# A change to a kernel

A Trainium2 kernel in raw Bass. Each change is traced through the code before it is run; then its result is given, and at the end why.

## The inputs

From the reference program:

~~~python
D_MODEL = 1024
BATCH = 1
SEQ = 256
DEPTH = 2
MLA_HEADS = 8
MLA_NOPE = 64
MLA_ROPE = 32
MLA_V = 64
MLA_QK = MLA_NOPE + MLA_ROPE
MLA_Q_RANK = 256
MLA_KV_RANK = 128
ROPE_THETA = 10000.0
Q_BLOCK = 128
MOBA_HEADS = 8
MOBA_HEAD_DIM = 64
MOBA_W = MOBA_HEADS * MOBA_HEAD_DIM
MOBA_BLOCK = 256
MOBA_TOPK = 3
MOBA_Q_CHUNK = 16
S5_GROUP = 16
S5_GROUPS = D_MODEL // S5_GROUP
S5_STATE = 64
S5_CHUNK = 128
DT_MIN = 1e-3
DT_MAX = 1e-1
D_FF = 4 * D_MODEL
EPS = 1e-6
N_EVEN = (DEPTH + 1) // 2
N_ODD = DEPTH // 2
IN_SIZES = [MLA_Q_RANK, MLA_KV_RANK, MLA_ROPE, MOBA_W, MOBA_W, MOBA_W]
IN_COLS = sum(IN_SIZES)
IN_SPLITS = [int(v) for v in np.cumsum(IN_SIZES)[:-1]]
MIX_WIDTH = MLA_HEADS * MLA_V + MOBA_W
DEPTH_2 = 1
D_MIX = D_MODEL
CONV_CH = D_MIX // 2
CONV_GROUPS = 8
CONV_K = 3
N_HEADS = 8
N_KV_HEADS = 2
HEAD_DIM = 64
ATTN_WIDTH = N_HEADS * HEAD_DIM
KV_WIDTH = N_KV_HEADS * HEAD_DIM
IN_WIDTH = 3 * CONV_CH + ATTN_WIDTH + 2 * KV_WIDTH
WINDOW = 128
BLOCK = 128
def setup_inputs(seed=0):
    out = dict(first_inputs(seed))
    for name, value in second_inputs(seed + 1).items():
        if name != "x":
            out[name + "_2"] = value
    return out
def setup_inputs(seed=0):
    import zlib
    import numpy as np
    out = dict(_drawn_inputs(seed))
    spreads = {}
    factors = {'mix_norm_g': 5.642,
     'g_cq': 8.0,
     'g_ckv': 8.0,
     'g_qn_mla': 8.0,
     'g_kn_mla': 8.0,
     'g_qn_moba': 8.0,
     'g_kn_moba': 8.0,
     'lam_re': 64.0,
     'lam_im': 30.368,
     'log_dt': 34.544,
     'b_re': 40.392,
     'b_im': 41.152,
     'c_re': 42.0,
     'c_im': 40.736,
     'b_ada_2': 3.953,
     'norm1_g_2': 2.674,
     'q_norm_g_2': 8.0,
     'k_norm_g_2': 8.0,
     'sinks_2': 200.0,
     'rel_bias_2': 11.591,
     'conv_out_g_2': 102.439,
     'attn_out_g_2': 100.492,
     'norm2_g_2': 30.16,
     'ffn_norm_g': 4.872,
     'peer_wq_2': 3.788,
     'peer_keys_2': 3.868,
     'peer_u_2': 4.853,
     'peer_v_2': 3.876}
    for name, (base, spread) in spreads.items():
        noise = np.random.default_rng([zlib.crc32(name.encode()), seed]).standard_normal(out[name].shape)
        drawn = base * np.exp(spread * noise) if base else spread * noise
        out[name] = jnp.asarray(drawn.astype(out[name].dtype))
    for name, factor in factors.items():
        out[name] = (out[name] * factor).astype(out[name].dtype)
    return out
~~~

## The kernel

This version passes the check below. Parts that the changes do not touch are left out, as marked.

~~~python
import math
from contextlib import ExitStack
import concourse.bass as bass
from concourse import mybir
import numpy as np
ALU = mybir.AluOpType
ACT = mybir.ActivationFunctionType
AX = mybir.AxisListType
F32 = mybir.dt.float32
F32R = mybir.dt.float32r
U32 = mybir.dt.uint32
I32 = mybir.dt.int32
# ... lines 13 to 21 left out
ND = 168
# ... lines 23 to 66 left out
        event = event if isinstance(event, tuple) else (event,)
# ... lines 68 to 99 left out
def build_in(ctx, nc, T, out):
# ... lines 101 to 105 left out
    ps = [ctx.enter_context(nc.psum_tensor(f"ps{i}", [128, 512], F32)) for i in range(8)]
    signals = []
    def sem(name):
        return ctx.enter_context(nc.semaphore(name))
# ... lines 110 to 125 left out
    bank = [signal(f"bank{i}_empty", Bank) for i in range(8)]
    hi_cut = signal("weights_hi")
    ahi_cut = signal("act_hi_cut")
    squared = signal("squared")
    rooted = signal("rooted")
    copied = signal("copied")
# ... lines 132 to 161 left out
    def V(off, *dims, p0=0, p1=128):
        n = 1
        for d in dims:
            n *= d
        ap = ar[p0:p1, off:off + n]
        if len(dims) == 2:
            ap = ap.rearrange("p (a b) -> p a b", a=dims[0])
        elif len(dims) == 3:
            ap = ap.rearrange("p (a b c) -> p a b c", a=dims[0], b=dims[1])
        return ap
# ... lines 172 to 176 left out
    def pb(i, *dims):
        n = 1
        for d in dims:
            n *= d
        ap = ps[i][:, 0:n]
        if len(dims) == 2:
            ap = ap.rearrange("p (a b) -> p a b", a=dims[0])
        elif len(dims) == 3:
            ap = ap.rearrange("p (a b c) -> p a b c", a=dims[0], b=dims[1])
        return ap
# ... lines 187 to 217 left out
    DEEP = (128 * ND, OFF_HN, OFF_HN + 1024, OFF_GB + 1024)
# ... lines 219 to 264 left out
    PROJ, QM, KV, KF, OO = 0, 3904, 5440, 7488, 9024
# ... lines 266 to 270 left out
    qm = V(QM, 2, 768)
    kv = V(KV, 2, 1024)
    q4 = qm.rearrange("p t (h d) -> p t h d", h=8)
    kf4 = V(KF, 2, 8, 96)
# ... lines 275 to 279 left out
    SQ_MOBA, SQ_K, SQ_Q = (SC + 3072, SC + 3584), SC + 3072, SC + 4608
# ... lines 281 to 372 left out
    last_gate = gate_cols[:, 8:16]
# ... lines 374 to 409 left out
    X = V(0, 128, ND)
    hT5 = V(20480, 8, 256)
    QP, SCO = 28672, 24576
    hU = V(SCO, 8, ND)
    row_h = [V(SCO + 2048, 1024), V(SCO + 3072, 1024), V(22528, 1024), V(23552, 1024)]
    row_acc, row_out = row_h, V(0, 8, 256)
    ROW_FIRST = (0, 32, 64, 80, 80 + LAST_ROWS)
    ROW_SUMS = {(24, 0): (0, LAST_ROWS + 16), (48, 0): (1, LAST_ROWS + 48), (60, 0): (2, LAST_ROWS)}
    N_ROWS = ROW_FIRST[4]
    row_g, row_a = [stat(f"rows {n}", N_ROWS) for n in ("gates", "products")]
    row_at = V(OFF_SM + SML["lre"][0], 96)[:, 0:N_ROWS]
# ... lines 421 to 423 left out
    passes = [("u", p) for p in range(N_ROWS)] + [("v", p) for p in range(N_ROWS)]
# ... lines 425 to 463 left out
    def spread_steps():
        n_left, s, emptied, known, late, due, queue = 4 * (64 - N_EARLY // 2), 0, 0, N_EARLY // 2, None, [], []
        n_spread = ND // 4
# ... lines 467 to 501 left out
        yield "late", late, ND
    def sync_program(e):
        e.dma_start(V(OFF_SM, SM_FIRST), T["small"][:, 0:SM_FIRST]).then_inc(small_in, 16)
        e.wait_ge(x_in[0], 16)
        for i, (_, source, _, _) in enumerate(plan):
# ... lines 507 to 511 left out
            if i == first_v - NRAW:
                e.wait_ge(*copied["u input"])
                e.dma_start(raw(first_v), plan[first_v][1]).then_inc(raw_place(first_v)[1], 16)
            if first_v < i < first_v + NRAW:
                e.wait_ge(*mm_done["spread", ND // 4 - NRAW + i - first_v])
# ... lines 517 to 526 left out
    def tensor_program(e):
# ... lines 528 to 604 left out
        def lin_tok(name, n, banks, ready, *use, ks=range(8), order=range(8)):
            for k in ks:
# ... lines 607 to 611 left out
                for t in range(2):
                    at_t = slice(t * 128, (t + 1) * 128)
# ... lines 614 to 616 left out
        def lin_tok_by_tiles(name, n, banks, ready, *use, order, between):
            yield from lin_tok(name, n, banks, ready, *use, ks=order[:4], order=order)
            yield from between
            pieces = []
            for t in range(2):
                at_t = slice(t * 128, (t + 1) * 128)
# ... lines 623 to 674 left out
        def heads_T(src, nh, d, rows, *key):
            for b in range((nh + 3) // 4):
                bk = head_bank(*key, b)
                if b == 0:
                    e.wait_ge(*scaled["heads", rows])
                bank[bk].take(e, "heads", key, b)
                for k in range(min(4, nh - 4 * b)):
                    o = (4 * b + k) * d
                    ins = e.transpose(ps[bk][0:d, k * 128:(k + 1) * 128], src[:, o:o + d], ident)
                ins.then_inc(*turned("heads", key, b))
                yield
        def mla_prep():
# ... lines 687 to 693 left out
            for t in range(2):
                yield from heads_T(V(KF + 768 * t, 768), 8, 96, "mla k", "mla", "k", t)
            for t in range(2):
                yield from heads_T(V(QM + 768 * t, 768), 8, 96, "mla q", "mla", "q", t)
        def moba_prep():
            for which in (1, 0):
                for t in range(2):
                    yield from heads_T(moba_rows(which, t), 8, 64, ("moba", which, t), "moba", which, t)
        def attention(name, att, ready):
            def scores(u):
# ... lines 704 to 709 left out
                if c["bias"] is None:
                    if u == 0:
                        e.wait_ge(*copied["mask"])
# ... lines 713 to 724 left out
            def values(u):
# ... lines 726 to 729 left out
                for h in range(2):
                    for kb in range(nk):
                        ins = mm(ps[bk][64 * h:64 * h + 64, 0:128], c["v"][h][kb], att.p(u)[:, h * nk + kb, :],
                                 kb == 0, kb == nk - 1)
                ins.then_inc(*mm_done(name, "values", u))
            yield from att_steps(att, (0, scores), (4, turn), (6, values))
        def ready0(u):
            if u == 0:
                e.wait_ge(*bank[head_bank("mla", "q", 1, 1)]["heads", ("mla", "q", 1), 1])
            if u == 8:
                e.wait_ge(*bank[7]["heads", ("moba", 0, 1), 1])
# ... lines 741 to 754 left out
        def down_last(name, j, side):
# ... lines 756 to 762 left out
            for t in range(2):
                at_t = slice(t * 128, (t + 1) * 128)
# ... lines 765 to 778 left out
        def down(name, units, layer, ada=None, side=iter(())):
            for j in range(units // 2):
# ... lines 781 to 784 left out
                for m in range(2):
                    for hf in range(2):
# ... lines 787 to 789 left out
                        for t in range(2):
                            if j == 0 and m == 0:
                                bank[2 + 2 * t + hf].take(e, name)
                            at_t = slice(t * 128, (t + 1) * 128)
# ... lines 794 to 851 left out
        def s5(values):
# ... lines 853 to 878 left out
            def out(b):
# ... lines 880 to 885 left out
                halves = [slice(64 * g, 64 * g + 64) for g in range(2)]
# ... lines 887 to 939 left out
        def conv(ready):
            for j in range(6):
                for m in range(2):
                    yield from lin_T("w_conv", 6 + j % 2, m, ready, "conv", j)
                yield
        def window():
# ... lines 946 to 954 left out
            def ready(u):
                if u < 2:
                    e.wait_ge(*bank[head_bank("window", "q", u, 0, 0)]["heads", ("window", "q", u, 0), 0])
                    e.wait_ge(*bank[head_bank("window", "k", u, 0)]["heads", ("window", "k", u), 0])
                elif 4 <= u < 6:
                    t = u - 4
                    e.wait_ge(*bank[head_bank("window", "q", t, 1, 0)]["heads", ("window", "q", t, 1), 0])
                if u == 0:
                    e.wait_ge(*win_p["bias"])
            yield from attention("window", window_att, ready)
        def group_rms(c, at_row):
# ... lines 966 to 972 left out
            e.wait_ge(*squared["group", c])
# ... lines 974 to 1018 left out
        def u_unit(j, m):
# ... lines 1020 to 1025 left out
            elif u == U_COPY:
                e.wait_ge(*copied["u input"])
# ... lines 1028 to 1031 left out
            for k in range(8):
                ins = mm(pb(j % 2, 2, ND)[:, m, :], w[:, k, :], src[:, k, 0:ND], k == 0, k == 7)
# ... lines 1034 to 1037 left out
        def rows_of_h():
# ... lines 1039 to 1047 left out
            e.wait_ge(*copied["part input"])
# ... lines 1049 to 1060 left out
                ins.then_inc(*mm_done("rows", n))
        def row_sum(g, at, k):
            n, o = ROW_FIRST[g + 1] - ROW_FIRST[g], 2 * ND + at
            if k == 0:
                e.wait_ge(*rows_v["pass", nth["v", ROW_FIRST[g + 1] - 1]])
            mm(ps[k][:, o:o + n], row_acc[g][:, 128 * k:128 * k + 128],
               (sm("i32"), sm("i32"), part_sum, last_sum)[g], False, False)
        def row_sums(g, at):
            for k in range(8):
                row_sum(g, at, k)
        def down_T(name):
            for j in range(63):
                hi, both_parts = HQ[j % 4][0], HQB[:, j % 4]
                for m in range(2):
                    first = j == 0 and m == 0
                    if (j, m) in ROW_SUMS:
                        row_sums(*ROW_SUMS[j, m])
                    for hf in range(2):
                        h, l = chunk(name)
                        if m == 0 and hf == 0:
                            e.wait_ge(*alo_cut[name, j])
                        for b in ((0, 2, 3, 1) if first else range(4)):
                            k, cols = 4 * hf + b, slice(128 * b, 128 * b + 128)
                            if first:
                                bank[k].take(e, name)
                            mm(pb(k, 2, ND), h[:, cols], both_parts[:, m, :, 0:ND], first, False)
                            ins = mm(pb(k, 2, ND)[:, 0, :], l[:, cols], hi[:, m, 0:ND], False, False)
                        ins.then_inc(*w_used())
            down_T_last(name)
        def down_T_last(name):
            hi, both_parts = HQ[63 % 4][0], HQB[:, 63 % 4]
            e.wait_ge(*alo_cut[name, 63])
            pieces = []
            def piece(i):
                while len(pieces) <= i:
                    pieces.append(chunk(name))
                return pieces[i]
            for hf in range(2):
                for b in range(4):
                    k, cols = 4 * hf + b, slice(128 * b, 128 * b + 128)
                    for m in range(2):
                        h, l = piece(2 * m + hf)
                        mm(pb(k, 2, ND)[:, 0, :], l[:, cols], hi[:, m, 0:ND], False, False)
                        ins = mm(pb(k, 2, ND), h[:, cols], both_parts[:, m, :, 0:ND], False, m == 1)
                        if m == 0:
                            row_sum(3, 0, k)
                    ins.then_inc(*mm_done("down bank", k))
        def back_to_tokens():
            for hf in range(2):
                for t in range(2):
                    bk = 4 * hf + t
                    for k in range(4 * hf, 4 * hf + 4):
                        e.wait_ge(*bank[k]["peer_v"])
                    bank[bk].take(e, "out", t, hf)
                    for kk in range(4):
                        ins = e.transpose(ps[bk][:, 128 * kk:128 * kk + 128],
                                          row_out[:, 4 * hf + kk, 128 * t:128 * t + 128], ident)
                    ins.then_inc(*mm_done("out", t, hf))
        e.wait_ge(*filled["zeros"])
        zeros = proj[:, 0, 0:128]
        for _ in range(9):
            mm(pb(2, 4, 128)[:, 0, :], zeros, zeros, True, True)
        e.wait_ge(*got_small)
        turn_x(0, 0, lambda t: e.wait_ge(x_in[t], 16))
        turn_x(0, 1, lambda t: None)
        keep_busy(8, 2, ident)
        in_ready = x_ready(0)
        run(lin_tok("w_in0", 512, (0, 1), in_ready, "in", 0))
        e.wait_ge(*got_rest)
        side = rank_norms()
        weave(lin_tok("w_in1", 512, (2, 3), in_ready, "in", 1), side)
        run(side)
        rank_matmuls()
        side = mla_prep()
        weave(lin_tok("w_in2", 512, (6, 7), in_ready, "in", 2), side)
        weave(lin_tok("w_in3", 416, (0, 1), in_ready, "in", 3), side)
        run(side)
        steps = mixer0()
        def mixed0(k):
            e.wait_ge(*bank[4]["mixer0", 2 * k])
            e.wait_ge(*bank[5]["mixer0", 2 * k + 1])
        def turn_half():
            for _ in range(4):
                yield
            turn_x(1, 0, lambda t: e.wait_ge(*bank[t]["w_o", 0]))
            yield
        first = lin_tok("w_o", 512, (0, 1), mixed0, "w_o", 0)
        for n, _ in enumerate(steps):
            if n >= mla_moba.n + N_STAGES - 1 - 8 - N_DRAIN:
                next(first)
        run(first)
        weave(lin_tok("w_o", 512, (2, 3), mixed0, "w_o", 1), turn_half())
        ffn(0, s5_tables(), lambda: turn_x(1, 1, lambda t: e.wait_ge(*bank[2 + t]["w_o", 1])))
        values = lin_tok("w_glu", 512, (0, 1), glu_ready, "glu_values", 0, ks=range(6))
        s5(values)
        glu(values)
        ffn(1, between=lambda: turn_x(3, 1, lambda t: e.wait_ge(*glu_v["added", 1, t])))
        norm(4)
        h_ready = norm_ready(4)
        run(lin_tok("w_qkv", 512, (0, 1), h_ready, "qkv", 0))
        run(lin_tok("w_qkv", 256, (2, 3), h_ready, "qkv", 1))
        gens = {c: group_rms(c, 3072 + 256 * c if c < 4 else 9216 + 256 * c) for c in (0, 2, 4, 6)}
        side = abreast(window(), groups(gens))
        weave(conv(h_ready), side)
# ... lines 1165 to 1206 left out
    def vector_program(e):
# ... lines 1208 to 1234 left out
        def mean_square(s):
            ss = stat(f"norm{s}", 3)[:, 0:2]
            e.wait_ge(*squared["norm", s])
# ... lines 1238 to 1247 left out
        def half_mean(s, tiles):
            ss = stat(f"norm{s}", 5)[:, 2 + tiles.start:2 + tiles.stop]
            e.wait_ge(*squared["norm", s, "half"])
# ... lines 1251 to 1276 left out
        def rank_norms():
            s4 = stat("ranks", 4)
            yield
            e.wait_ge(*squared["ranks"])
# ... lines 1281 to 1296 left out
                   ALU.mult).then_inc(bank[4 + t].sem, 1)
        cosv = sm("cos").rearrange("p (t a d) -> p t a d", t=2, a=1)
        sinv = sm("sin").rearrange("p (t a d) -> p t a d", t=2, a=1)
        rtmp = [V(SC + 2048 + 256 * m, 2, 8, 16) for m in range(4)]
        def rope_parts(src, nh):
            return src[:, :, :, 0:16], src[:, :, :, 16:32], [r[:, :, 0:nh, :] for r in rtmp]
        def rope_products(src, nh, name):
            c, s = B(cosv, [128, 2, nh, 16]), B(sinv, [128, 2, nh, 16])
            x1, x2, m = rope_parts(src, nh)
            if name == "q":
                e.wait_ge(*roped["k"])
            tt(m[0], x1, c, ALU.mult)
            tt(m[1], x2, s, ALU.mult)
            tt(m[2], x1, s, ALU.mult)
            tt(m[3], x2, c, ALU.mult).then_inc(*roped(name, "products"))
        def rope_sums(src, nh, name):
            x1, x2, m = rope_parts(src, nh)
            e.wait_ge(*roped[name, "products"])
            tt(x1, m[0], m[1], ALU.subtract)
            tt(x2, m[2], m[3], ALU.add).then_inc(*roped(name))
        def heads_sum(n, d, sq_at, event):
            r = stat(f"heads {event}", n)
            e.wait_ge(*squared["heads", event])
            e.tensor_reduce(r, V(sq_at, n, d), AX.X, ALU.add).then_inc(*stats("heads_sum", event))
            e.wait_ge(*stats["heads_sum", event])
            ts(r, r, 1.0 / d, EPS, ALU.mult, ALU.add).then_inc(*stats("heads_var", event))
        def heads_scale(src, n, d, event):
            r = stat(f"heads {event}", n)
            e.wait_ge(*rooted["heads", event])
            e.reciprocal(r, r).then_inc(*stats("heads_rs", event))
            e.wait_ge(*stats["heads_rs", event])
            tt(src, src, B(r.unsqueeze(2), [128, n, d]), ALU.mult).then_inc(*scaled("heads", event))
        def scale_heads(src, n, d, sq_at, event):
            yield
            heads_sum(n, d, sq_at, event)
            yield
            heads_scale(src, n, d, event)
        def moba_heads(which, t):
            return moba_rows(which, t).rearrange("p (a b) -> p a b", a=8)
        def moba_q():
            e.wait_ge(*bank[1]["in", 0])
            rope_products(kr4, 1, "k")
            rope_sums(kr4, 1, "k")
            for t in range(2):
                heads_sum(8, 64, SQ_MOBA[t], ("moba", 0, t))
            for t in range(2):
                heads_scale(moba_heads(0, t), 8, 64, ("moba", 0, t))
        def prepare():
            e.wait_ge(*bank[5]["uq"])
            rope_products(q4[:, :, :, 64:96], 8, "q")
# ... lines 1347 to 1363 stand in the diff
            for t in range(2):
                yield
                heads_scale(moba_heads(1, t), 8, 64, ("moba", 1, t))
        def attention(name, att):
            def mask(u):
                c = att.units[u]
                K, bk = c["K"], att.bank(u)
                sv, sp, nm = att.s(u), pb(bk, 2, K), att.NM[:, u, :]
                e.wait_ge(*mm_done[name, "scores", u])
                if c["bias"] is None:
                    e.tensor_reduce(nm, sp, AX.X, ALU.max, negate=True).then_inc(*masked(name, u))
                else:
                    if u >= 5:
                        e.wait_ge(*turned[name, u - 5])
                    if u == 0:
                        e.wait_ge(*gains["sinks"])
                    for h in range(2):
                        ins = e.tensor_tensor_reduce(sv[:, h, :], sp[:, h, :], c["bias"][:, h, :], -1.0,
                                                     c["less_sink"][:, h:h + 1], ALU.add, ALU.min, nm[:, h:h + 1])
                    ins.then_inc(bank[bk].sem, 1)
                    e.wait_ge(*bank[bk][name, u])
                    tt(att.SE[:, u, :], c["sink"], nm, ALU.add).then_inc(*masked(name, u))
            def norm(u):
                sv, dn = att.s(u), att.DN[:, u, :]
                if att.units[u]["sink"] is None:
                    e.wait_ge(*bank[att.bank(u)][name, u])
                else:
                    e.wait_ge(*exped[name, u])
                    tt(dn, dn, att.SE[:, u, :], ALU.add).then_inc(*shared(name, "sum", u))
                    e.wait_ge(*shared[name, "sum", u])
                e.reciprocal(dn, dn).then_inc(*shared(name, "inverse", u))
                e.wait_ge(*shared[name, "inverse", u])
                ts(sv[:, 0, :], sv[:, 0, :], dn[:, 0:1], None, ALU.mult)
                ts(sv[:, 1, :], sv[:, 1, :], dn[:, 1:2], None, ALU.mult).then_inc(*shared(name, u))
            def probs(u):
                bk = 2 + u % 2
                if u % 2 == 0 and name == "mixer0":
                    e.wait_ge(*turned[name, u])
                    if u >= 3:
                        e.wait_ge(*mm_done[name, "values", u - 3])
                    e.tensor_copy(att.p(u), pb(bk, att.units[u]["K"] // 64, 128)).then_inc(bank[bk].sem, 1)
            def low_result(u):
                if name == "mixer0":
                    hi, lo = att.units[u]["o"]
                    e.wait_ge(*ahi_cut["mixed0", u])
                    tt(lo, ps[4 + u % 2][:, 0:128], hi.bitcast(F32), ALU.subtract).then_inc(bank[4 + u % 2].sem, 1)
            yield from att_steps(att, (1, mask), (3, norm), (5, probs), (8, low_result))
        def add_to_x(bk, t, j, event, gate=None):
            xs = xr[:, t, 512 * j:512 * (j + 1)]
# ... lines 1413 to 1463 left out
        def ada_end():
# ... lines 1465 to 1467 left out
            tt(last_gate, last_gate, sm("bgate"), ALU.add).then_inc(*ada_v("last gate"))
# ... lines 1469 to 1483 left out
        def ffn(layer, side=iter(())):
# ... lines 1485 to 1523 left out
            half_mean(after, slice(1, 2))
            norm_scale(after, 1)
        def s5_tables():
            t1, t2 = V(TA, 8, 4, 16), V(TB, 8, 4, 16)
            def product(w, r, src, pr, pi):
                q = slice(8 * r, 8 * r + 8)
# ... lines 1530 to 1557 left out
            for r in range(4):
                yield from product(0, r, c5, PCR, PCI)
                yield from product(1, r, b5, PBR, PBI)
# ... lines 1561 to 1575 left out
            def double(k):
                n = 2 ** k
                lo, up = slice(0, n), slice(n, 2 * n)
# ... lines 1579 to 1596 left out
            def double_by_halves(k):
                n = 2 ** k
                lo, up = slice(0, n), slice(n, 2 * n)
                e.wait_ge(*tab_v["turn", k - 1])
                for half in range(2):
                    rows = slice(16 * half, 16 * half + 16)
# ... lines 1603 to 1621 left out
            for k in range(1, 5):
                yield from double(k)
            yield from double_by_halves(5)
# ... lines 1625 to 1629 left out
            for jj in range(4):
                rows = slice(32 * jj, 32 * jj + 32)
# ... lines 1632 to 1637 left out
        def gelu_low(b):
            c = slice(2 * b, 2 * b + 2)
# ... lines 1640 to 1642 left out
        def s5():
# ... lines 1644 to 1668 left out
            def back(b):
                q = slice(8 * b, 8 * b + 8)
# ... lines 1671 to 1725 left out
        def conv():
            ready = None
            for j in range(6):
                for m in range(2):
                    yield from lin_T()
# ... lines 1731 to 1736 left out
        def window():
            def heads(first, n):
                return pj2[:, :, first:first + 64 * n].rearrange("p t (a b) -> p t a b", a=n)
            def scale(n, event):
                r = stat(f"heads {event}", 2 * n)
                e.wait_ge(*rooted["heads", event])
                e.reciprocal(r, r).then_inc(*stats("heads_rs", event))
                e.wait_ge(*stats["heads_rs", event])
                src = heads(0 if n == 8 else 512, n)
                tt(src, src, B(r.rearrange("p (t a) -> p t a", t=2).unsqueeze(3), [128, 2, n, 64]),
                   ALU.mult).then_inc(*scaled("heads", event))
# ... lines 1748 to 1754 left out
            scale(2, "window k")
            yield
            scale(8, "window q")
            for _ in range(5):
                yield
            yield from attention("window", window_att)
# ... lines 1761 to 1790 left out
        def pick(t):
            if t == 0:
                e.wait_ge(*pick_v["gates", 1])
            for m in range(0, 16, 2):
                if m % 4 == 0:
                    e.wait_ge(*bank[score_bank(t, m // 4)]["key_scores", t, m // 4])
                yield from top16([(scs[:, t, i, :], TVa[:, i, :], TIa[:, i, :], TMP[i % 2][:, 0:128])
# ... lines 1798 to 1815 left out
            for h in range(0, 8, 2):
                yield from top16([(CAND[:, i, :], TV[:, i, :], TI[:, i, :], TMP[i % 2][:, 0:N_PAIRS]) for i in (h, h + 1)],
# ... lines 1818 to 1836 left out
            for which, pf, row, op in ((0, PM, "starts", ALU.is_ge), (1, PJf, "iota16", ALU.is_equal)):
                if which == 1:
                    e.wait_ge(*pick_v["split_f", t])
                for q in range(2):
                    r, h4 = slice(64 * q, 64 * q + 64), slice(4 * q, 4 * q + 4)
# ... lines 1842 to 1897 left out
        def row_indices():
            for g in range(2):
                old, s = slice(64 + 32 * g, 96 + 32 * g), slice(32 * g, 32 * g + 32)
                for sg in range(4):
                    new, cols = slice(32 * sg, 32 * sg + 32), slice(32 * sg, 32 * sg + 32)
                    stt(row_a[new, s], RIA[1][old, cols], 128.0, RIA[0][old, cols], ALU.mult, ALU.add)
                    e.tensor_copy(row_g[new, s], RIA[2][old, cols])
            s, last = slice(64, 80), slice(80, N_ROWS)
# ... lines 1906 to 1930 left out
        def row_pass(n):
# ... lines 1932 to 1937 left out
            if kind == "v" and p in ROW_FIRST:
                own = slice(ROW_FIRST[g], ROW_FIRST[g + 1])
# ... lines 1940 to 2018 left out
        for t in range(2):
# ... lines 2020 to 2024 left out
            if t == 0:
                half_mean(5, slice(0, 2))
# ... lines 2027 to 2071 left out
        for k in range(8):
            e.wait_ge(*copied["row_out", k])
            stt(row_out[:, k, 0:ND], pb(k, 2, ND)[:, 0, :], last_gate[:, k:k + 1], row_out[:, k, 0:ND], ALU.mult,
# ... lines 2075 to 2081 left out
    def scalar_program(e):
        at = dict(n=0, cut=0, last=end["peer_wq"] - 1)
        def act(o, a, f, **k):
            return e.activation(o, a, f, **k)
        def copy(o, a):
            return e.activation(o, a, ACT.Copy)
# ... lines 2088 to 2100 left out
        def cut_x(s, ks):
            for k in ks:
                if k % 2 == 0:
                    e.wait_ge(*turned["x", s, k // 2])
                ins = act(HH[:, k, :].rearrange("p (t n) -> p t n", t=2), turned_x(s, k), ACT.Copy,
                          scale=x_gain(s)[:, k:k + 1])
                if k % 2 == 1:
                    ins.then_inc(*ahi_cut("x", s, k // 2))
        def square(s, t, place):
            return act(place, xr[:, t, :], ACT.Square, accum_out=stat(f"norm{s}", 3)[:, t:t + 1])
        def squares(s, ready, places):
# ... lines 2112 to 2114 left out
            ins.then_inc(*squared("norm", s))
        def root(s, t):
            st = stat(f"norm{s}", 5)
            e.wait_ge(*squared["norm", s, t])
            e.wait_ge(*stats["eps" if s < 5 and t == 0 else "norm half", s])
            act(st[:, t:t + 1], st[:, t:t + 1], ACT.Sqrt, bias=st[:, 2 + t:3 + t],
                scale=1.0 / 1024).then_inc(*rooted("norm", s, t))
        def rows_roots(s, scratch, name):
# ... lines 2123 to 2126 left out
            act(V(scratch, 1024), xr[:, 0, :], ACT.Square, accum_out=st[:, 0:1]).then_inc(*squared("norm", s, 0))
            root(s, 0)
            e.wait_ge(*bank[4][name])
            act(V(scratch + 1024, 512), xr[:, 1, 0:512], ACT.Square,
                accum_out=st[:, 3:4]).then_inc(*squared("norm", s, "half"))
            e.wait_ge(*bank[5][name])
            act(V(scratch, 512), xr[:, 1, 512:1024], ACT.Square, accum_out=st[:, 1:2]).then_inc(*squared("norm", s, 1))
            root(s, 1)
        def half_squares(s, half, t, at):
            return act(V(20480 + 512 * (2 * half + t), 512), xr[:, t, 512 * half:512 * half + 512], ACT.Square,
                       accum_out=stat(f"norm{s}", 5)[:, at + t:at + t + 1])
        def norm(s, gain, shift):
# ... lines 2139 to 2142 left out
            for k in range(8):
                if k % 2 == 0:
                    e.wait_ge(*shifted["norm", s, k])
                    copy(HH[:, k, :], hT[:, k, :]).then_inc(*ahi_cut("norm", s, k))
                    act(hT[:, k + 1, :].rearrange("p (t n) -> p t n", t=2), pb(4 + k // 2, 2, 2, 128)[:, 1],
                        ACT.Identity, bias=shift[:, k + 1:k + 2],
                        scale=gain[:, k + 1:k + 2]).then_inc(bank[4 + k // 2].sem, 1)
# ... lines 2150 to 2154 left out
        def lin_tok(done=None, begun=0, cut=0):
            for k in range(begun, 8):
                if k >= cut:
                    chunk()
                if k == 7 and done is not None:
                    done()
                yield
        def lin_T(cut=0):
            for k in range(2):
                if k >= cut:
                    chunk()
                yield
        def in_block(j, cut=0):
            n = in_w[j]
            def done():
                e.wait_ge(w_used.sem, end[f"w_in{j}"])
                if j == 3:
                    copy(ident_r, ident).then_inc(*copied("mask"))
                if j == 0:
                    e.wait_ge(*stats["norm_rs", 0])
                for t in range(2):
                    act(proj[:, t, 512 * j:512 * j + n], pb(in_bank[j] + t, n), ACT.Copy,
                        scale=stat("norm0", 3)[:, t:t + 1]).then_inc(bank[in_bank[j] + t].sem, 1)
            return lin_tok(done, cut=cut)
        def rank_norms():
            s4 = stat("ranks", 4)
            e.wait_ge(*bank[1]["in", 0])
            act(V(SC + 768, 256), proj[:, 0, 0:256], ACT.Square, accum_out=s4[:, 0:1])
            act(V(SC + 1024, 128), proj[:, 0, 256:384], ACT.Square, accum_out=s4[:, 2:3]).then_inc(*squared("ranks", 0))
            e.wait_ge(*squared["ranks", 0])
            act(V(SC + 768, 256), proj[:, 1, 0:256], ACT.Square, accum_out=s4[:, 1:2])
            act(V(SC + 1024, 128), proj[:, 1, 256:384], ACT.Square, accum_out=s4[:, 3:4]).then_inc(*squared("ranks"))
            yield
            e.wait_ge(*stats["ranks_var"])
            act(s4, s4, ACT.Sqrt).then_inc(*rooted("ranks"))
            yield
            yield
            yield
        def rank_rows():
            for hf in range(2):
                e.wait_ge(*mm_done["ukv", hf])
                for t in range(2):
                    bk = 6 * t + hf
                    copy(kv[:, t, hf * 512:(hf + 1) * 512], pb(bk, 512)).then_inc(bank[bk].sem, 1)
            s5_angles()
            chunk()
            for t in range(2):
                heads_root(8, ("moba", 0, t))
            e.wait_ge(*mm_done["uq"])
            for t in range(2):
# ... lines 2205 to 2210 stand in the diff
            r = stat(f"heads {event}", n)
            e.wait_ge(*stats["heads_var", event])
            act(r, r, ACT.Sqrt).then_inc(*rooted("heads", event))
        def moba_heads(which, t):
            return moba_rows(which, t).rearrange("p (a b) -> p a b", a=8)
        def scale_heads(src, n, d, sq_at, event, before=None):
            r = stat(f"heads {event}", n)
            if before is not None:
                e.wait_ge(*stats["heads_sum", before])
            act(V(sq_at, n, d), src, ACT.Square).then_inc(*squared("heads", event))
            yield
            e.wait_ge(*stats["heads_var", event])
            act(r, r, ACT.Sqrt).then_inc(*rooted("heads", event))
            yield
        def heads_T(nh, d, t, dst, gain, scaled_gain, *key):
            for b in range((nh + 3) // 4):
                bk = head_bank(*key, b)
                m = min(4, nh - 4 * b)
                e.wait_ge(*turned["heads", key, b])
                if scaled_gain is not None:
                    e.wait_ge(*gains[scaled_gain])
                act(dst[0:d, 4 * b:4 * b + m, t * 128:(t + 1) * 128],
                    ps[bk][0:d, 0:m * 128].rearrange("p (a b) -> p a b", a=m), ACT.Copy,
                    scale=gain).then_inc(bank[bk].sem, 1)
                yield
        def prepare():
            e.wait_ge(*roped["k"])
            e.wait_ge(*bank[7]["ukv"])
            for t in range(2):
                copy(kf4[:, t, :, 64:96], B(kr4[:, t, :, :], [128, 8, 32]))
                ins = copy(kf4[:, t, :, 0:64], kv4[:, t, :, 0:64])
            ins.then_inc(*copied("mla k"))
# ... lines 2243 to 2261 stand in the diff
                heads_square(moba_heads(1, t), 8, 64, SQ_MOBA[t], ("moba", 1, t))
            yield from heads_T(8, 96, 0, qt1, sm("gqmla", 96), "gqmla", "mla", "q", 0)
            heads_root(8, ("moba", 1, 0))
            heads_root(8, ("moba", 1, 1))
            act(stat("exp table", 1), sm("ones")[:, 0:1], ACT.Exp)
            yield from heads_T(8, 96, 1, qt1, sm("gqmla", 96), "gqmla", "mla", "q", 1)
        def moba_prep():
            for which, dst, g in ((1, kt2, "gkmoba"), (0, qt2, "gqmoba")):
                for t in range(2):
                    yield from heads_T(8, 64, t, dst, sm(g, 64), "gqmoba" if which == 0 else None, "moba", which, t)
        def attention(name, att):
            def exps(u):
                c, sv, nm, bk = att.units[u], att.s(u), att.NM[:, u, :], att.bank(u)
                e.wait_ge(*masked[name, u])
                if c["bias"] is None and u >= 5:
                    e.wait_ge(*turned[name, u - 5])
                src = pb(bk, 2, c["K"]) if c["bias"] is None else sv
                for h in range(2):
                    ins = act(sv[:, h, :], src[:, h, :], ACT.Exp, bias=nm[:, h:h + 1],
                              scale=1.0 if c["bias"] is None else -1.0, accum_out=att.DN[:, u, h:h + 1])
                if c["sink"] is None:
                    ins.then_inc(bank[bk].sem, 1)
                else:
                    act(att.SE[:, u, :], att.SE[:, u, :], ACT.Exp).then_inc(*exped(name, u))
            def probs(u):
                bk = 2 + u % 2
                if u % 2 == 1 or name != "mixer0":
                    e.wait_ge(*turned[name, u])
                    if u >= 3:
                        e.wait_ge(*mm_done[name, "values", u - 3])
                    copy(att.p(u), pb(bk, att.units[u]["K"] // 64, 128)).then_inc(bank[bk].sem, 1)
            def result(u):
                bk = 4 + u % 2
                e.wait_ge(*mm_done[name, "values", u])
                if name == "mixer0":
                    copy(att.units[u]["o"][0], ps[bk][:, 0:128]).then_inc(*ahi_cut("mixed0", u))
                else:
                    copy(att.units[u]["o"], ps[bk][:, 0:128]).then_inc(bank[bk].sem, 1)
            yield from att_steps(att, (2, exps), (5, probs), (7, result))
        def mixer0():
            moba, steps = moba_prep(), attention("mixer0", mla_moba)
            for _ in range(8):
                next(steps)
                next(moba, None)
            run(moba)
            for n, _ in enumerate(steps, 8):
                if n >= mla_moba.n + N_STAGES - 1 - N_DRAIN:
                    chunk()
        def mix_out(side=iter(()), left=0, begun=0):
# ... lines 2311 to 2337 left out
        def ffn(layer, x_ready, side=iter(())):
# ... lines 2339 to 2351 left out
            for j in range(16):
# ... lines 2353 to 2364 left out
                elif j == 4:
                    x_ready(1)
                    square(s, 1, V(7168, 1024)).then_inc(*squared("norm", s))
                elif j == 12:
                    e.wait_ge(*squared["norm", s])
# ... lines 2370 to 2378 left out
        def s5_tables():
            yield
            e.wait_ge(*got_ssm)
            e.wait_ge(*squared["norm", 0])
            for ri in range(2):
                e.wait_ge(*tab_v["gain", ri])
                for g in range(2):
                    ins = act(masked_b[:, :, ri, 16 * g:16 * g + 16], b5[:, ri], ACT.Copy, scale=mask(g))
# ... lines 2387 to 2389 left out
            def spread(w, r, ri, g):
# ... lines 2391 to 2393 left out
                return act(dst, powers[w][ri], ACT.Copy, scale=mask(g, -1 if w == 0 and ri else 1))
# ... lines 2395 to 2510 left out
        def conv():
            for j in range(6):
                bk = 6 + j % 2
                for m in range(2):
                    yield from lin_T()
# ... lines 2516 to 2518 left out
        def window():
            e.wait_ge(*bank[1]["qkv", 0])
            act(V(12288, 2, 512), pj2[:, :, 0:512], ACT.Square).then_inc(*squared("heads", "window q"))
            e.wait_ge(*bank[3]["qkv", 1])
            act(V(13312, 2, 128), pj2[:, :, 512:640], ACT.Square).then_inc(*squared("heads", "window k"))
            for _ in range(4):
                yield
            heads_root(16, "window q")
            heads_root(4, "window k")
# ... lines 2528 to 2536 left out
            yield from attention("window", window_att)
        def group_rms(c, src, at_row, ready):
            r = stat(f"group{c}", 8)
            ready()
            act(V(at_row, 2, 256), src, ACT.Square).then_inc(*squared("group", c))
# ... lines 2542 to 2551 left out
        def pick():
            R3 = RIA[2].rearrange("p (h k) -> p h k", h=8)
            for t in (1, 0):
                for n in range(PICK_EXP[t]):
                    if t == 1 and n == PICK_ROWS - 2:
                        copy(part_h.rearrange("p k (a b) -> p k a b", a=8),
                             B(hT5[:, :, 176:192].unsqueeze(2), [128, 8, 8, 16]))
                        copy(last_rows.rearrange("p (a b) -> p a b", a=LAST_PARTS),
                             B(ident[:, ND - 128:48].unsqueeze(1), [128, LAST_PARTS, LAST_ROWS]))
                        copy(last_h.rearrange("p k (a b) -> p k a b", a=LAST_PARTS),
                             B(hT5[:, :, ND:176].unsqueeze(2),
                               [128, 8, LAST_PARTS, LAST_ROWS])).then_inc(*copied("part input"))
# ... lines 2564 to 2577 left out
        def one_hot(s):
# ... lines 2579 to 2581 left out
            for k in range(2, 4):
# ... lines 2583 to 2589 left out
                ins = act(ob[:, k, :], ob[:, k, :], ACT.Relu, bias=gT[:, n:n + 1], scale=ng[:, s, k - 2:k - 1])
# ... lines 2591 to 2600 left out
        def u_early(j):
            e.wait_ge(*u_done["unit", 2 * j + 1])
            act(X[:, 2 * j:2 * j + 2, :], pb(j % 2, 2, ND), ACT.Gelu_apprx_tanh).then_inc(bank[j % 2].sem, 1)
        scratch = dict(used=None)
        def u_late(j, to):
            bk = j % 2
            e.wait_ge(*u_done["unit", 2 * j + 1])
            if to < ND:
                ins = act(X[:, 2 * j:2 * j + 2, to:ND], pb(bk, 2, ND)[:, :, to:ND], ACT.Gelu_apprx_tanh)
            if to > 0:
# ... lines 2611 to 2613 left out
                ins = act(V(OFF_SCR, 2, 256)[:, :, 0:to], pb(bk, 2, ND)[:, :, 0:to], ACT.Gelu_apprx_tanh)
            ins.then_inc(bank[bk].sem, 1)
        def rows_of_h(ns):
            e.wait_ge(*pick_v[("axis", 1, 14), 4, 1])
            for n in ns:
                e.wait_ge(*mm_done["rows", n])
                half = slice(512 * (n % 2), 512 * (n % 2) + 512)
# ... lines 2621 to 2645 left out
        for t in range(2):
            heads_square(moba_heads(0, t), 8, 64, SQ_MOBA[t], ("moba", 0, t))
# ... lines 2648 to 2691 left out
        ins.then_inc(*squared("norm", 5, "half"))
        for t in range(2):
            e.wait_ge(*x_added[("w_out", 1), t])
            half_squares(5, 1, t, 0).then_inc(*squared("norm", 5, t))
            root(5, t)
        norm(5, stat("gain2", 8), modT[:, 2, :])
        for j in range(8):
            for m in range(2):
                if j + m > 0:
                    run(lin_T())
            e.wait_ge(w_used.sem, end["peer_wq"] - 32 + 4 * (j + 1))
            copy(qp[:, 2 * j:2 * j + 2, :], pb(j % 2, 2, 256)).then_inc(bank[j % 2].sem, 1)
            if j in (2, 4, 6):
                scores(j // 2 - 1)
        scores(3)
        side = pick()
        for j in range(N_EARLY // 2):
            for _ in range(4):
                next(side, None)
            u_early(j)
        run(side)
        e.wait_ge(*turned["picked", 0])
        for h in range(2):
            ins = copy(hU[:, 4 * h:4 * h + 4, :], hT5[:, 4 * h:4 * h + 4, 0:ND])
        ins.then_inc(*copied("u input"))
        waiting = []
        after_products = {nth["u", ROW_FIRST[g + 1] - 1] + 2: g for g in range(4)}
        def ready(j):
            if j == 0:
                e.wait_ge(*gated["spread", ND // 4 - 1])
            elif j == 1:
                e.wait_ge(*gated["u", 63])
        for what, *a in spread_steps():
            if what == "units":
                copy_rest(waiting)
            elif what == "row" and a[0] in after_products:
                row_gelu(after_products[a[0]])
            elif what == "cut":
                at["last"] = end["peer_wq"] + 1
                cut_ahead()
            elif what == "first":
                copy_rest(waiting)
                cut_pair("peer_v", 0, X[:, 0:2, :], ready)
            elif what == "ones":
                one_hot(*a)
            elif what == "empty":
                waiting.append(a)
            elif what == "late":
                copy_rest(waiting)
                u_late(*a)
        at["last"] = len(chunks) - 1
# ... lines 2743 to 2751 stand in the diff
                e.wait_ge(*x_added["peer", t, hf])
                e.dma_start(out[0, 128 * t:128 * t + 128, 512 * hf:512 * hf + 512],
                            xr[:, t, 512 * hf:512 * hf + 512]).then_inc(out_done, 16)
        e.wait_ge(out_done, 64)
    def gpsimd_program(e):
        def tt(o, a, b, op):
            return e.tensor_tensor(o, a, b, op)
        e.wait_ge(*got_small)
        def lows(s):
            hT = V(20480, 8, 256)
            for k in POOL_LOWS:
                e.wait_ge(*ahi_cut["norm", s, k])
                tt(HL[:, k, :], hT[:, k, :], HH[:, k, :].bitcast(F32), ALU.subtract).then_inc(*alo_pool("norm", s, k))
        def ts(o, a, s1, s2, op0, op1=None):
            return e.tensor_scalar(o, a, s1, s2, op0, op1) if op1 is not None else e.tensor_scalar(o, a, s1, None, op0)
        step = dict(n=0)
        def then(ins):
            ins.then_inc(*tab_p("step", step["n"]))
            e.wait_ge(*tab_p["step", step["n"]])
            step["n"] += 1
        def s5_powers():
            L, LI, LT = sm("lre"), sm("lim"), sm("ldt")
            dt, em, ex, th, sn, cs, hs, t1, t2, xx, nn, rr, pp, s2n, kk = [trow(29 + k) for k in range(15)]
            cm1, are, aim, den = xx, nn, rr, pp
            cr, ci = trow(PCR), trow(PCI)
            LOG2E = 1.0 / math.log(2.0)
            def expo(want_em):
                then(ts(xx, xx, -87.0, 88.0, ALU.max, ALU.min))
                then(ts(nn, xx, LOG2E, 12582912.0, ALU.mult, ALU.add))
                then(ts(nn, nn, 12582912.0, None, ALU.subtract))
                then(ts(rr, nn, -0.693359375, None, ALU.mult))
                then(tt(rr, rr, xx, ALU.add))
                then(ts(pp, nn, 2.12194440e-4, None, ALU.mult))
                then(tt(rr, rr, pp, ALU.add))
                then(ts(pp, rr, 1.0 / 5040, 1.0 / 720, ALU.mult, ALU.add))
                for c in (1.0 / 120, 1.0 / 24, 1.0 / 6, 0.5, 1.0):
                    then(tt(pp, pp, rr, ALU.mult))
                    then(ts(pp, pp, c, None, ALU.add))
                then(tt(pp, pp, rr, ALU.mult))
                then(ts(nn, nn, 127.0, 8388608.0, ALU.add, ALU.mult))
                then(e.tensor_copy(s2n.bitcast(I32), nn))
                then(tt(pp, pp, s2n, ALU.mult))
                then(tt(ex, pp, s2n, ALU.add))
                if want_em:
                    then(ts(em, s2n, 1.0, None, ALU.subtract))
                    then(tt(em, em, pp, ALU.add))
            def square(dr, di, sr, si):
                tt(t1, sr, sr, ALU.mult)
                tt(t2, si, si, ALU.mult)
                then(tt(di, sr, si, ALU.mult))
                tt(dr, t1, t2, ALU.subtract)
# ... lines 2803 to 3064 left out
def kernel(**inputs):
    import concourse.bacc as _bacc
    from concourse import mybir as _mybir
    from concourse.bass_utils import run_bass_kernel_spmd as _run
# ... lines 3069 to 3079 left out
~~~

## The check

Each version is built for the chip and then run in the instruction-level simulator with its race detector on. The run must end, and the outputs must be finite and agree with the reference within bounds. A version can fail by a data race, a semaphore race, a deadlock, NaN or inf, wrong values, a read of memory that it has not written, or a refusal by the build. The simulator fills memory that was never written with NaN and refuses most reads of bytes that still belong to an earlier tile. The race detector takes semaphore waits and drains, with what follows from them, as order. Queue order serves between TensorE's matmuls and transposes, except in the row-tile case below; on another engine it does not order a compute instruction's write after an earlier compute instruction's read, whatever the distance. It also counts as data races, when nothing orders them, two engines on one PSUM bank and 32-partition quadrant, reads included; two matmuls from different row tiles of one tiling mode into one bank and quadrant; and two Pool instructions in which different Q7 cores both read or both write the same 16 partitions, the cores being counted from each operand's start partition. A wait on an engine's compute instruction covers its earlier compute instructions. Most reads of SBUF or PSUM bytes last written under another tensor's name are refused, padding included.

## Change 1, to the kernel above

~~~diff
--- before.py
+++ after.py
@@ -1347,17 +1347,18 @@
             yield
             rope_sums(q4[:, :, :, 64:96], 8, "q")
             yield
+            yield
             heads_sum(16, 96, SQ_K, "mla k")
             yield
             yield
             heads_scale(V(KF, 16, 96), 16, 96, "mla k")
             yield
+            yield
             heads_sum(16, 96, SQ_Q, "mla q")
             yield
             yield
+            yield
             heads_scale(V(QM, 16, 96), 16, 96, "mla q")
-            yield
-            yield
             for t in range(2):
                 yield
                 heads_sum(8, 64, SQ_MOBA[t], ("moba", 1, t))
@@ -2205,6 +2206,13 @@
                 for hf in range(2):
                     bk = 2 + 2 * t + hf
                     copy(qm[:, t, hf * 384:(hf + 1) * 384], pb(bk, 384)).then_inc(bank[bk].sem, 1)
+        def heads_square_by_tiles(src, n, d, sq_at, event):
+            for t in range(2):
+                heads = slice(n // 2 * t, n // 2 * (t + 1))
+                ins = act(V(sq_at, n, d)[:, heads], src[:, heads], ACT.Square)
+                if t == 1:
+                    ins.then_inc(*squared("heads", event))
+                yield
         def heads_square(src, n, d, sq_at, event):
             act(V(sq_at, n, d), src, ACT.Square).then_inc(*squared("heads", event))
         def heads_root(n, event):
@@ -2243,19 +2251,16 @@
             yield
             e.wait_ge(*copied["mla k"])
             e.wait_ge(*stats["heads_sum", ("moba", 0, 1)])
-            heads_square(V(KF, 16, 96), 16, 96, SQ_K, "mla k")
+            yield from heads_square_by_tiles(V(KF, 16, 96), 16, 96, SQ_K, "mla k")
+            yield
+            heads_root(16, "mla k")
             yield
             e.wait_ge(*roped["q"])
-            heads_square(V(QM, 16, 96), 16, 96, SQ_Q, "mla q")
-            yield
-            heads_root(16, "mla k")
-            yield
-            yield
-            yield
-            heads_root(16, "mla q")
-            yield
+            yield from heads_square_by_tiles(V(QM, 16, 96), 16, 96, SQ_Q, "mla q")
             for t in range(2):
                 yield from heads_T(8, 96, t, kt1, sm("gkmla", 96), None, "mla", "k", t)
+                if t == 0:
+                    heads_root(16, "mla q")
             e.wait_ge(*bank[7]["in", 2])
             e.wait_ge(*stats["heads_sum", "mla q"])
             for t in range(2):
@@ -2743,9 +2748,7 @@
         down("peer_v", 128, lambda j: X[:, 2 * j:2 * j + 2, :], ready)
         for k in range(8):
             e.wait_ge(*mm_done["down bank", k])
-            act(row_out[:, k, 0:ND], pb(k, 2, ND)[:, 1, :], ACT.Copy,
-                scale=last_gate[:, k:k + 1])
-            act(row_out[:, k, ND:256], ps[k][:, 2 * ND:2 * ND + N_ROWS], ACT.Copy,
+            act(row_out[:, k, :], ps[k][:, ND:2 * ND + N_ROWS], ACT.Copy,
                 scale=last_gate[:, k:k + 1]).then_inc(*copied("row_out", k))
         for hf in range(2):
             for t in range(2):
~~~

### Trace

1. The diff in order.
- Vector `prepare`: a yield is added after `rope_sums(... "q")`, one after the "mla k" scale, and one before the "mla q" scale; two after it are removed.
- Scalar: new generator `heads_square_by_tiles`, two Square instructions over halves of 16 heads, one increment of `squared`, two yields.
- Scalar `prepare`: "mla k" and "mla q" squares are split. `heads_root(16, "mla k")` moves before the wait on `roped["q"]`. `heads_root(16, "mla q")` moves between the two tiles of `heads_T` for k.
- Scalar tail: two Copy activations into `row_out[:, k, ...]` become one, reading `ps[k][:, ND:2 * ND + N_ROWS]`.

2. Vector order. The issue order stays rope sums, sum k, scale k, sum q, scale q, moba sums. Each `stats` and `scaled` increment keeps its rank among these. Numbering slots by yields from `rope_products` as V0:
- old: rope sums V1, sum k V2, scale k V4, sum q V5, scale q V7, first moba sum V10.
- new: rope sums V1, sum k V3, scale k V5, sum q V7, scale q V10, first moba sum V11.
The generator is one yield longer before the moba sums. The line that drains it is left out.

3. Split square shapes. For n = 16, `slice(n // 2 * t, n // 2 * (t + 1))` gives 0:8 and 8:16. `V(sq_at, 16, 96)[:, heads]` is [128, 8, 96], and `src[:, heads]` has the same shape. The halves cover 768 + 768 = 1536 words, the whole of the old write. ACTIVATE from SBUF to SBUF in fp32 is legal. Only t == 1 increments `squared("heads", event)`. Is the first half covered by that? A wait on an engine's compute instruction covers its earlier compute instructions, so `e.wait_ge(*squared["heads", event])` in `heads_sum` covers both halves.

4. Scratch for k. SQ_K is SC+3072 to SC+4608; SQ_MOBA is SC+3072 and SC+3584, 512 words each. Vector reads the latter in the moba 0 sums. The scalar line `e.wait_ge(*stats["heads_sum", ("moba", 0, 1)])` stands before both K halves and covers the t = 0 sum too. KF data comes from `copied["mla k"]`, also waited for first.

5. Scratch for q. SQ_Q is SC+4608 to SC+6144, disjoint from SQ_K, so writing it does no harm to SQ_K. The source QM is written by rope sums. Does moving the k root ahead of `e.wait_ge(*roped["q"])` expose a read? The wait still stands directly before the q squares; the k root touches only its stat tile, guarded by `stats["heads_var", "mla k"]`.

6. In-place scales. `heads_scale` for k writes KF and waits for `rooted["heads", "mla k"]`, which Scalar raises after both K halves. For q the root still follows both Q halves, and Vector's scale of QM waits for it. The later moba squares rewrite SC+3072 to SC+4096 after `e.wait_ge(*stats["heads_sum", "mla q"])`; that sum follows sum k on Vector, so SQ_K has been read. No hazard remains here.

7. Semaphore ranks on Scalar. `squared`: mla k, mla q, then moba 1, as before. `rooted`: moba 0, mla k, mla q, moba 1, as before. Only Scalar raises these in the printed lines, so each wait value stays tied to its event. Bank increments in `heads_T` keep their order k0, k1, q0, q1; the q root raises no bank.

8. Scalar slots, counted from the first yield after the copies, S1 onward:
- old: K squares S1, Q squares S2, root k S3, root q S6, first k `heads_T` S7.
- new: K halves S1 and S2, nothing S3, root k S4, Q halves S5 and S6, first k `heads_T` S7, second S8, root q at the start of S9 followed by tile 1, then S11 for the moba squares and q `heads_T`.
From S7 on, the yield positions are unchanged, so interleaving with `in_block` is the same. In particular `e.wait_ge(*bank[7]["in", 2])`, an increment by Scalar itself, stays behind the same block step.

9. Can the engines wait in a circle? Chain for k: S2 → V3 sum → S4 root → V5 scale → Tensor turns → S7 copy. Chain for q: V1 → S5, S6 → V7 sum → S9 root → V10 scale → Tensor turns q → S11. Every link goes forward in its engine's order. Tensor's transposes for k wait only on `scaled["heads", "mla k"]`, which no longer precedes or follows anything of q on Scalar; the copies at S7 and S8 therefore need nothing from root q.

10. Woven weight cuts could add edges. Scalar waiting for Vector: old pairs S3/V2 and S6/V5 had one slot of slack; new pairs S4/V3 and, through Tensor, S11/V10 have one, S9/V7 two. Vector waiting for Scalar: old V2/S1, V4/S3; new V3/S2, V5/S4, V7/S6, V10/S9, none tighter than one, and V11 against the squares in S11 is looser than the old V10. The smallest slack does not shrink for these pairs. The Tensor slot offset and the ring sizes are in left-out lines.

11. One ordering did disappear: k tile 0 is copied into `kt1` before Scalar has waited for the q sum. Could `kt1` share bytes with SQ_Q? Its address is left out, so this stays open. The printed lines show no overlap. The copy still follows scale k through `turned`, hence Vector's rope and k-sum reads, so rtmp and SQ_K are already free.

12. Tail merge. `hT5[:, :, ND:176]` broadcast to `LAST_ROWS` gives LAST_ROWS = 8, so N_ROWS = 88. Source: columns 168 to 336 + 88 = 424, width 256; destination `row_out[:, k, :]` is 256 wide. `pb(k, 2, ND)[:, 1, :]` was columns 168:336 and went to 0:168; columns 336:424 went to 168:256. The merged copy maps every column identically. It lies inside the 512-column bank, all columns written by `both_parts` and row-sum matmuls.

13. Waits around it: `mm_done["down bank", k]` sits on the last matmul of bank k, after `row_sum(3, 0, k)`, and matmuls complete in program order. Vector's `stt` waits for `copied["row_out", k]`, so it does not share the bank with Scalar's read. Scale is the same [128, 1] pointer, legal on ScalarE.

14. Weighing: no fault follows from the printed lines. The riskiest new access is the early write of `kt1` tile 0, with its address unseen; next is the order of root q, closed by `e.wait_ge(*stats["heads_var", event])` being reachable from squares issued at S6. The version is expected to pass, the residual risk being an overlap race or a slot-dependent deadlock.

Verdict before the run: it passes the check (chance of passing: 84 in 100).

### Result

The version passed the check. It also gave the right result on a Trainium2 chip.

## Why change 1 passed

A near version failed with a data race:

~~~text
PsumBankConflict: PSUM bank conflict (core 0): DVE READ(ps0) and the earlier Activation READ(ps0) both use PSUM bank 0, partitions 0-31, and nothing orders them: the earlier instruction is Activation instruction #1528 and engine DVE is only synchronized with Activation instructions through #1527.
Prior Instruction I-4339 : ACT Activation out=[dt.float32@arena_set+168:[[44863, 128], [1, 88]]] in=[dt.float32@ps0_set+336:[[512, 128], [1, 88]], 0, dt.float32@arena_set+43887:[[44863, 128], [1, 1]], 0] func=ActivationFunctionType.Copy  update:S[copied]++1
[cut]
~~~

From that version to this one:

~~~diff
--- before.py
+++ after.py
@@ -1111,5 +1111,4 @@
                     bk = 4 * hf + t
                     for k in range(4 * hf, 4 * hf + 4):
-                        e.wait_ge(*copied["row_sums", k])
                         e.wait_ge(*bank[k]["peer_v"])
                     bank[bk].take(e, "out", t, hf)
@@ -2750,8 +2749,6 @@
         for k in range(8):
             e.wait_ge(*mm_done["down bank", k])
-            act(row_out[:, k, 0:ND], pb(k, 2, ND)[:, 1, :], ACT.Copy,
+            act(row_out[:, k, :], ps[k][:, ND:2 * ND + N_ROWS], ACT.Copy,
                 scale=last_gate[:, k:k + 1]).then_inc(*copied("row_out", k))
-            act(row_out[:, k, ND:256], ps[k][:, 2 * ND:2 * ND + N_ROWS], ACT.Copy,
-                scale=last_gate[:, k:k + 1]).then_inc(*copied("row_sums", k))
         for hf in range(2):
             for t in range(2):
~~~

After `mm_done["down bank", k]`, Scalar and Vector both read bank k: Scalar copies `ps[k][:, ND:2 * ND + N_ROWS]`, and Vector's `stt` reads `pb(k, 2, ND)[:, 0, :]`. The columns are disjoint, but the rule goes by bank and quadrant, reads included; it is stated in the check and in the Trainium skill's PSUM page. The merged Copy is Scalar's only read of the bank at this point. It carries `.then_inc(*copied("row_out", k))`, and Vector waits with `e.wait_ge(*copied["row_out", k])` before its `stt`.

The near version had two Copies, and `row_out` was raised on the first. The second, reading columns 336 to 423, raised `copied["row_sums", k]`, for which the diff shows only Tensor waiting. The message names that second Copy: `[1, 88]` from `ps0_set+336`, Activation #1528, with Vector synchronized only through #1527. The Vector read is likely the `stt` for k = 0.

Merging keeps the column map. Columns 168 to 423 are 256 columns and fill `row_out[:, k, :]`, so the dropped `row_sums` event leaves no read uncovered. The earlier hunks reorder squares and roots, but each wait still stands before its use.

The trace in hindsight. The forecast was right. Step 13 decided it: `stt` waits for `copied["row_out", k]`, now raised by Scalar's only read of that bank there. Step 12's numbers recount: LAST_ROWS 8, N_ROWS 88, width 256.
False: step 9, "wait only on `scaled["heads", "mla k"]`"; Tensor's `heads_T` also calls `bank[bk].take`. Its "no longer precedes or follows anything of q on Scalar" is wrong too: the k copies in S7 and S8 stand between the q halves (S5, S6) and root q (S9).
Step 14 ranks the unseen `kt1` address as the riskiest access; the near run shows that the shared bank read was the place to name. Steps 10 and 11 rested on left-out lines; the pass settles the `kt1` overlap and slot deadlock for the checker, and the chip result was right.

To carry over. When a PSUM copy on one engine is split or merged while another engine reads the same bank, check that the other engine's wait covers the last access to that bank and quadrant, even when the columns are disjoint and both sides only read.
